# A change to a kernel

A Trainium2 kernel in raw Bass. Each change is traced through the code before it is run; then its result is given, and at the end why.

## The inputs

From the reference program:

~~~python
D_MODEL = 2048
BATCH = 1
SEQ = 512
DEPTH = 2
N_MEM = 256
Q_BLOCK = 128
RMS_EPS = 1e-6
NEG_INF = -1e30
MAX_POS_OFFSET = 1024
S5_WIDTH = 1024
S5_GROUP = 16
S5_GROUPS = S5_WIDTH // S5_GROUP
S5_STATE = 64
S5_DT_MIN = 1e-3
S5_DT_MAX = 1e-1
FOX_HEADS = 8
FOX_HEAD_DIM = 128
FOX_WIDTH = FOX_HEADS * FOX_HEAD_DIM
FOX_FORGET_BIAS = 2.0
MEM_HEADS = 4
MEM_HEAD_DIM = 128
MEM_WIDTH = MEM_HEADS * MEM_HEAD_DIM
MLA_HEADS = 8
MLA_Q_RANK = 512
MLA_KV_RANK = 512
MLA_NOPE = 128
MLA_ROPE = 64
MLA_V = 128
MLA_WIDTH = MLA_HEADS * MLA_V
ROPE_THETA = 10000.0
NSA_HEADS = 8
NSA_KV_GROUPS = 2
NSA_HEAD_DIM = 128
NSA_WIDTH = NSA_HEADS * NSA_HEAD_DIM
NSA_KV = NSA_KV_GROUPS * NSA_HEAD_DIM
NSA_CMP_LEN = 32
NSA_CMP_STRIDE = 16
NSA_CMP_HIDDEN = 256
NSA_SLC_BLOCK = 64
NSA_SLC_TOPK = 16
NSA_WINDOW = 512
FORCE_SCORE = 1e6
T5_BUCKETS = 32
T5_MAX_DIST = 1024
N_EVEN = (DEPTH + 1) // 2
N_ODD = DEPTH // 2
EVEN_IN = sum(EVEN_SPLITS)
ODD_IN = sum(ODD_SPLITS)
~~~

The reference program's inputs, by name, type and shape:

~~~text
x: float32 [1, 512, 2048]
mem: float32 [1, 256, 2048]
positions: int32 [1, 512]
norm_g: float32 [2, 2048]
mem_norm_g: float32 [2048]
final_norm_g: float32 [2048]
t5_table: float32 [32, 8]
w_out: float32 [2, 2560, 2048]
mem_w_kv: float32 [2, 2048, 1024]
even_w_in: float32 [1, 2048, 7176]
s5_lam_re: float32 [1, 64, 64]
s5_lam_im: float32 [1, 64, 64]
s5_log_dt: float32 [1, 64]
s5_b_re: float32 [1, 64, 64, 16]
s5_b_im: float32 [1, 64, 64, 16]
s5_c_re: float32 [1, 64, 16, 64]
s5_c_im: float32 [1, 64, 16, 64]
s5_d: float32 [1, 64, 16]
s5_w_glu: float32 [1, 1024, 1024]
fox_b_f: float32 [1, 8]
odd_w_in: float32 [1, 2048, 6744]
mla_g_cq: float32 [1, 512]
mla_g_ckv: float32 [1, 512]
mla_w_uq: float32 [1, 512, 1536]
mla_w_ukv: float32 [1, 512, 2048]
nsa_cmp_pe: float32 [1, 2, 32, 128]
nsa_cmp_w1: float32 [1, 2, 4096, 256]
nsa_cmp_w2: float32 [1, 2, 256, 128]
~~~

## The kernel

This version passes the check below. Parts that the changes do not touch are left out, as marked.

~~~python
import numpy as np
import math
from contextlib import ExitStack
import concourse.bass as bass
from concourse import mybir
F32 = mybir.dt.float32
F32R = mybir.dt.float32r
I32 = mybir.dt.int32
BF16 = mybir.dt.bfloat16
ACT = mybir.ActivationFunctionType
ALU = mybir.AluOpType
AX = mybir.AxisListType.X
ds = bass.ds
P = 128
D = 2048
T = 512
# ... lines 17 to 41 left out
def build(nc, a):
    x, mem = a["x"][0], a["mem"][0]
    out = a["out"][0]
    with ExitStack() as ctx:
        def sb(name, shape, dt=F32):
            return ctx.enter_context(nc.sbuf_tensor(name, shape, dt))
        def sem(name):
            return ctx.enter_context(nc.semaphore(name))
# ... lines 50 to 61 left out
        A = sb("A", [P, 40, T], F32R)
        stage = sb("stage", [P, 4, COLS])
        with nc.sbuf_tensor("S", [P, 16384], F32, side="right") as S:
            pass
        S_rounded = ctx.enter_context(nc.sbuf_tensor("S_rounded", [P, 16384], F32R, side="right"))
# ... lines 67 to 74 left out
        fast_sum, fast_act, fast_dve, fast_fin = sem("fast_sum"), sem("fast_act"), sem("fast_dve"), sem("fast_fin")
        w_hi = sem("w_hi")
        w_lo = sem("w_lo")
        slot_used = sem("slot_used")
        banks_free = sem("banks_free")
# ... lines 80 to 85 stand in the diff
        const_ok = sem("const_ok")
        gains_first = sem("gains_first")
        gnat = S[0:4 * KD, 16256:16384]
        rows_in = [sem(f"rows_in{t}") for t in range(4)]
        MEM_PIECES = [slice(0, 256), slice(256, 512), slice(512, 1024), slice(1024, 1536), slice(1536, 2048)]
# ... lines 91 to 110 left out
        def job(name, w, k_tiles, chunks, cols=COLS, nf=4, mode="F", n=T, hi=0, lo=16, to_stage=True, parts=None, turned=(), spc=None, pair=False):
            spc = spc or k_tiles // 2
            j = dict(name=name, w=w.rearrange("(k p) n -> p k n", p=P), spc=spc, chunks=chunks, cols=cols,
# ... lines 114 to 121 left out
            j["more_slots"] = PAIR_SLOTS - 2 * spc if pair else 0
            j["more_banks"] = PAIR_READS - 2 * nf if pair else 0
            j["more_done"] = PAIR_PRODUCTS - 2 * (nf - 1) if pair else 0
            count["slot"] += spc * chunks + j["more_slots"]
# ... lines 126 to 138 left out
        E2 = job("E2", w_even[:, 5120:5128], KD, 1, cols=8, nf=1, spc=1)
        last_free[:] = banks_of_e1
        GLU = job("GLU", a["s5_w_glu"][0], 8, 2, hi=32, lo=8, to_stage=False)
# ... lines 142 to 145 left out
        FAST = dict(slot0=count["slot"], stored0=count["stored"])
# ... lines 147 to 164 left out
        def sp_slot(sp, j, c, s, n, q, rounds, early, part0):
            if not early:
                sp.wait_ge(w_lo, n - 3)
            if j is O1L and s < RAW:
                sp.wait_ge(w_lo, O1L["slot0"])
# ... lines 170 to 187 left out
        def act_slot(act, j, n, q, rounds, early):
            halves = 0
            if isinstance(n, int):
                pairs = list(range(O1["slot0"] + O1["spc"], O1["slot0"] + 2 * O1["spc"])) + list(range(O2["slot0"], O2["slot0"] + O2["spc"]))
                halves = len([m for m in pairs if m <= n and m % RAW == n % RAW])
                halves -= len([m for m in range(FAST["slot0"], O1L["slot0"]) if m <= n and m % RAW == n % RAW])
            added = added_slots()
            if isinstance(n, int) and n in added:
                k = added.index(n)
                act.wait_ge(w_added[k % 2], 16 * (k // 2 + 1) + added_before(n))
            else:
                skipped = len([m for m in added if m < (n if isinstance(n, int) else j["slot0"]) and m % RAW == q])
                act.wait_ge(w_loaded[q], rounds * 16 + 16 * (1 + halves - skipped))
            if not early:
                act.wait_ge(slot_used, n - 3)
            if j is E2:
                nc.scalar.activation(gate_split(q, 0), gate_raw(q), ACT.Copy).then_inc(w_hi, 1)
                return
            nc.scalar.activation(wsp[:, q, 0, :, 0:j["cols"]], wraw[:, q, :, 0:j["cols"]], ACT.Copy).then_inc(w_hi, 1)
# ... lines 207 to 213 left out
        def pe_part(pe, j, c, s, n, q, free, bank, m0, m1, waits=True):
            turned = j["mode"] == "T" or (isinstance(c, int) and c in j["turned"])
            nf = j["nf"]
            for m in range(m0, m1):
                kk, f, i = m // (3 * nf), m // 3 % nf, m % 3
                if s == j["spc"] - 1 or (s == 0 and (j is OUT0A or j is OUT1A)):
# ... lines 220 to 234 left out
                if turned:
                    lhs = A[:, tile, o + f * P:o + f * P + P]
                    rhs = wsp[:, q, wp, kk, :]
                    dst = PS[:, bank + f, :]
                else:
                    lhs = wsp[:, q, wp, kk, f * P:f * P + min(P, j["cols"])]
                    rhs = A[:, tile, o:o + j["n"]]
                    dst = PS[0:min(P, j["cols"]), bank + f, 0:j["n"]]
                mm = nc.tensor.matmul(dst, lhs, rhs, start=(s == 0 and kk == 0 and i == 0),
                                      stop=(s == j["spc"] - 1 and kk == 1 and i == 2))
                if s == j["spc"] - 1 and kk == 1 and i == 2 and f < nf - 1:
                    mm.then_inc(bank_done, 1)
                if m == 6 * nf - 1:
                    mm.then_inc(slot_used, 1)
        def pe_slot(pe, j, c, s, n, q, free, bank=0):
            pe_part(pe, j, c, s, n, q, free, bank, 0, 6 * j["nf"])
        def chunk_slots(j, c):
            for s in range(j["spc"]):
                base = j["slot0"] + s
                if isinstance(c, int):
                    n = base + c * j["spc"] + (j["more_slots"] if c == 3 else 0)
                    yield s, n, n % RAW, n // RAW, n < RAW
                else:
                    assert j["spc"] % RAW == 0
                    yield s, c * j["spc"] + base, base % RAW, c * (j["spc"] // RAW) + base // RAW, False
# ... lines 260 to 262 left out
        def pe_free(j, c):
# ... lines 264 to 272 left out
            if j is GLU and c == 1:
                free[0] = E2["bank0"] + 1
            return free, second
        def pe_rows_last(pe, j, c, held, midway=None):
# ... lines 277 to 279 left out
            for f in range(4):
                for s, n, q, r, early in slots[-held:]:
                    if f == 0:
                        pe.wait_ge(w_lo, n + 1)
                    if f == 3 and s == j["spc"] - 1 and midway:
                        midway()
                    for m in range(6):
                        kk, i = m // 3, m % 3
                        wp, ap = ((0, j["hi"]), (0, j["lo"]), (1, j["hi"]))[i]
                        mm = nc.tensor.matmul(PS[:, 4 + f, :], A[:, ap + 2 * s + kk, f * P:f * P + P], wsp[:, q, wp, kk, :], start=False,
                                              stop=(s == j["spc"] - 1 and m == 5))
                    if f == 3:
                        mm.then_inc(slot_used, 1)
# ... lines 293 to 301 left out
        def pe_forget_gates(pe):
# ... lines 303 to 307 left out
            for kt in order:
                first, last = kt == order[0], kt == order[-1]
                for low in ((False, True) if first else (True, False)):
                    rows, ap = (8, E2["lo"]) if low else (16, E2["hi"])
# ... lines 312 to 315 left out
            mm.then_inc(slot_used, 1)
# ... lines 317 to 325 left out
        def dve_evac_rows(dve, j):
# ... lines 327 to 330 left out
            for f in range(4):
                dve.wait_ge(*((bank_done, j["done0"] + f + 1) if f < 3 else (slot_used, j["slot0"] + j["spc"])))
                dve.wait_ge(row_scales, 3)
                nc.vector.tensor_tensor(stage[:, f, 0:NMEM], PS[:, f, 0:NMEM], memB, ALU.mult).then_inc(banks_free, 1)
        def act_evac_cols(act, j):
            act.wait_ge(stored, 16 * j["stored0"])
            act.wait_ge(rows_ok, 1)
            for f in range(2):
                act.wait_ge(*((bank_done, j["done0"] + 1) if f < 1 else (slot_used, j["slot0"] + j["spc"])))
                nc.scalar.activation(stage[:, f, :], PS[:, f, :], ACT.Copy, scale=memR[:, f:f + 1]).then_inc(banks_free, 1)
            act_store(act, j, 0)
        def act_evac(act, j, c, func=ACT.Copy, scale=1.0):
            if not (isinstance(c, int) and c * 1 + j["stored0"] == 0):
                act.wait_ge(stored, c * 16 + j["stored0"] * 16)
            for f in range(j["nf"]):
                if f < j["nf"] - 1:
                    act.wait_ge(bank_done, c * (j["nf"] - 1) + (j["done0"] + f + 1))
                else:
                    act.wait_ge(slot_used, c * j["spc"] + (j["slot0"] + j["spc"]))
                n = j["n"] if j["mode"] == "F" else COLS
                rows, bank = (16, 4) if j is E2 else (min(P, j["cols"]), 6 if j is O2 else f)
                nc.scalar.activation(stage[0:rows, f, 0:n], PS[0:rows, bank, 0:n], func, scale=scale).then_inc(banks_free, 1)
# ... lines 353 to 361 left out
        def store_rows(j, c):
# ... lines 363 to 367 left out
            rows = lambda v: v.rearrange("(f p) t -> p f t", p=P)
# ... lines 369 to 449 left out
        def act_scale(act, v, t, cs):
            o, i, r = scaled_rows(v, t, cs)
            nc.scalar.activation(o, i, ACT.Copy, scale=r).then_inc(scale_act, 1)
# ... lines 453 to 468 left out
        def act_first(act, kk):
            j, (_, n, q, r, early) = plan[0], first_slots(plan[0])[0]
            act.wait_ge(w_loaded[q], 16)
            nc.scalar.activation(wsp[:, q, 0, kk, :], wraw[:, q, kk, :], ACT.Copy).then_inc(*((first_hi, 1) if kk == 0 else (w_hi, 1)))
# ... lines 473 to 550 left out
        def dve_tile(dve, v, k):
# ... lines 552 to 555 left out
            if k == 8 and v["k"] == 1:
                dve.wait_ge(slot_used, E0["slot0"])
# ... lines 558 to 560 left out
        def pe_tile(pe, v, k):
# ... lines 562 to 571 left out
            rows = scaled if v["k"] == 2 else hrows
# ... lines 573 to 626 left out
        def act_half_tile(act, v, h, k):
            bank, cs = half_bank(h, k)
            act.wait_ge(half_pe, 2 * h + k // 2 + 1)
            nc.scalar.activation(normed(v, k, False)[:, 256 * h:256 * h + 256], PS[:, bank, cs], ACT.Copy, scale=gcol[:, v["g"], k:k + 1]).then_inc(half_hi, 1)
# ... lines 631 to 636 left out
        def pe_half_slot(pe, j, s, h, kk):
# ... lines 638 to 648 left out
            if h == 1 and kk == 1:
                mm.then_inc(slot_used, 1)
# ... lines 651 to 877 left out
        def act_prep(act, s):
            if s == 5:
                act.wait_ge(prepT, 1)
                nc.scalar.activation(prm, PS[:, 4, 0:256].rearrange("p (k j) -> p k j", k=8), ACT.Copy).then_inc(prepE, 1)
            if s == 7:
                act.wait_ge(prepT, 2)
                for i in range(2):
                    for h in range(2):
                        for e in range(2):
                            src = PS[e * 64:e * 64 + 64, 4 + 2 * i + h, :].rearrange("p (j k c) -> p j k c", j=16, k=2)[:, :, e, :]
                            nc.scalar.activation(ct[e * 64:e * 64 + 64, i, 16 * h:16 * h + 16, :], src, ACT.Copy).then_inc(prepE, 1)
# ... lines 889 to 1106 left out
        def act_kt(act, m):
# ... lines 1108 to 1110 left out
            nc.scalar.activation(KT, PS[:, 7, 0:128], ACT.Copy).then_inc(kt_ev, 1)
# ... lines 1112 to 1114 left out
        def act_u(act, m):
            act.wait_ge(u_in, 32 * (m + 1))
            act.wait_ge(*((set_pe, 3 * m - 1) if m else (cprime, 7)))
            nc.scalar.activation(Ug.rearrange("p g (s c) -> p s g c", s=8), Un.rearrange("p s (g c) -> p s g c", g=4), ACT.Copy).then_inc(set_ev, 1)
        def act_set(act, m):
# ... lines 1120 to 1122 left out
            for i in range(2):
                nc.scalar.activation(WT[:, i], PS[:, 4 + i, :].rearrange("p (j q) -> p j q", j=4), ACT.Copy).then_inc(set_ev, 1)
# ... lines 1125 to 1127 left out
            nc.scalar.activation(US.rearrange("p (e k) n -> p k e n", e=2), PS[:, 6, :].rearrange("p (k e n) -> p k e n", k=4, e=2), ACT.Copy).then_inc(set_ev, 1)
# ... lines 1129 to 1137 left out
        def act_x(act, m):
# ... lines 1139 to 1141 left out
            nc.scalar.activation(BU, PS[:, 4, :].rearrange("p (i j n) -> p i j n", i=2, j=4), ACT.Copy).then_inc(x_ev, 1)
# ... lines 1143 to 1154 left out
        def act_y(act, m):
# ... lines 1156 to 1158 left out
            nc.scalar.activation(Yn.rearrange("p t (j c) -> p j t c", j=4), PS[:, 7, :].rearrange("p (j t c) -> p j t c", j=4, t=8),
                                 ACT.Copy).then_inc(yn_ev, 1)
# ... lines 1161 to 1167 left out
        def act_yt(act, m):
# ... lines 1169 to 1171 left out
            for late in range(2):
                src = PS[64 - 64 * late:128 - 64 * late, 4, :].rearrange("p (u e n) -> p u e n", u=4, e=2)
                nc.scalar.activation(yT.rearrange("p e n (u b) -> p b u e n", b=2)[:, late], src, ACT.Copy).then_inc(y_ev, 1)
# ... lines 1175 to 1229 left out
        def act_z(act, s):
# ... lines 1231 to 1238 left out
            if s in (6, 7):
# ... lines 1240 to 1242 left out
                nc.scalar.activation(A[:, 32 + k:36 + k, :], zS[:, k:k + 4, :], ACT.Copy).then_inc(zhi_ok, 1)
        def dve_z(dve, i):
            dve.wait_ge(gates_half, 1)
            for k in (2 * i, 2 * i + 1):
                dve.wait_ge(zhi_ok, 1 + k // 4)
                nc.vector.tensor_tensor(A[:, 8 + k, :], zS[:, k, :], A[:, 32 + k, :].bitcast(F32), ALU.subtract).then_inc(zlo_ok, 1)
# ... lines 1249 to 1252 left out
        def act_glu(act, c):
            for f in range(4):
                k = 4 * c + f
                act.wait_ge(*((bank_done, GLU["done0"] + 3 * c + f + 1) if f < 3 else (slot_used, GLU["slot0"] + 4 * (c + 1))))
# ... lines 1257 to 1259 left out
        def dve_glu(dve, c):
            for f in range(4):
                k = 4 * c + f
                dve.wait_ge(banks_free, GLU["bank0"] + k + 1)
# ... lines 1264 to 1269 left out
                nc.vector.tensor_copy(A[:, k, :], yvS[k % 2]).then_inc(mixs, 1)
                dve.wait_ge(mixs, 3 * k + 2)
                nc.vector.tensor_tensor(A[:, KM + k, :], yvS[k % 2], A[:, k, :].bitcast(F32), ALU.subtract).then_inc(mixs, 1)
# ... lines 1273 to 1309 left out
        X_BLOCK = {"P6": (1, 0), "P1": (0, 0), "P7": (0, 1)}
# ... lines 1311 to 1358 left out
        def act_x_high(act, j, i, p):
            if (i, p) in X_AFTER:
                act.wait_ge(slot_used, j["slot0"] + j["spc"] + X_AFTER[i, p])
            act.wait_ge(comb, comb_at(j, "s%d" % (5 - i), p))
            nc.scalar.activation(x_sum(i, False, p), x_temp(i, p), ACT.Copy).then_inc(comb_hi, 1)
# ... lines 1364 to 1391 left out
        def x_tile(j, product, kt, low):
            if product in X_BLOCK:
                rows, half = X_BLOCK[product]
# ... lines 1395 to 1397 left out
        def pe_pair(pe, j):
            for i, product, s, n, q, r in pair_slots(j):
# ... lines 1400 to 1414 left out
                mm.then_inc(slot_used, 1)
# ... lines 1416 to 1455 left out
        def act_half_high(act, product):
            i = HALF_OF[product]
            for p in range(2):
# ... lines 1459 to 1463 left out
                nc.scalar.activation(half_sum(product, False, p), half_temp(i, p), ACT.Copy).then_inc(comb_hi, 1)
# ... lines 1465 to 1506 left out
        def sp_fast(sp, e):
            for s in range(2):
                if e:
                    sp.wait_ge(w_lo, fast_slot(e - 1, "P2", s) + 1)
                else:
                    sp.wait_ge(w_lo, max(n for n in range(FAST["slot0"] - RAW, FAST["slot0"]) if n % RAW == 2 + s) + 1)
                sp_fast_load(sp, e, 0, 0, 1, s)
            for s in range(2):
                if e:
                    sp.wait_ge(w_lo, fast_slot(e - 1, "P7", s) + 1)
                else:
                    sp.wait_ge(w_lo, max(n for n in range(FAST["slot0"] - RAW, FAST["slot0"]) if n % RAW == s) + 1)
# ... lines 1519 to 1571 left out
        def fast_done(eng, e, product):
            eng.wait_ge(slot_used, fast_slot(e, product, 1) + 1)
        def act_fast_first(act, e):
# ... lines 1575 to 1577 left out
            nc.scalar.activation(fast_acc, fast_product(e, "P5"), ACT.Copy).then_inc(fast_act, 1)
        def act_fast_cross(act, e):
            fast_done(act, e, "P1")
            act.wait_ge(stored, 16 * (FAST["stored0"] + e))
            nc.scalar.activation(fast_out(0, 1), fast_product(e, "P1"), ACT.Copy).then_inc(fast_act, 1)
        def act_fast_finish(act, e):
            cc_ = FAST_CHUNKS[e][0]
            act.wait_ge(fast_dve, FAST_READS * (e + 1))
            if cc_ in (2, 3, 7):
                nc.scalar.activation(stage[:, :, :], stage[:, :, :], ACT.Copy, scale=INV_SQ).then_inc(fast_fin, 1)
# ... lines 1588 to 1639 left out
        def act_fast(act, e):
            for i in range(14):
# ... lines 1642 to 1660 left out
                act.wait_ge(slot_used, n - 3)
                nc.scalar.activation(fast_split(n % RAW, 0), fast_raw(FAST_RAW[product], s), ACT.Copy).then_inc(w_hi, 1)
# ... lines 1663 to 1679 left out
        def fast_moving(product, kt, low):
            if product in X_BLOCK:
                rows, half = X_BLOCK[product]
                return A[:, (16 if low else 0) + 8 * half + kt, 256 * rows:256 * rows + 256]
            return half_sum(product, low, kt // 4)[:, kt % 4, :]
        def fast_moving_both(product, kt):
            if product in X_BLOCK:
                rows, half = X_BLOCK[product]
# ... lines 1688 to 1725 left out
        def pe_fast(pe, e):
            for i in range(14):
# ... lines 1728 to 1734 left out
                mm.then_inc(slot_used, 1)
                if (e, i) in ((2, 0), (3, 3)):
                    pe_c_half(pe, e - 2)
        def dve_pair_read(dve, j, product, f):
# ... lines 1739 to 1741 left out
            dve.wait_ge(*((bank_done, j["done0"] + 3 + done + 1) if f == 0 else (slot_used, j["slot0"] + j["spc"] + end + 1)))
# ... lines 1743 to 1747 left out
        def dve_sums_and_pair(dve, j, h0):
            slots = list(chunk_slots(j, 0))
            dve.wait_ge(a_fin, (2 if j is OUT0B else MLA.done) + HEADS0)
            dve.wait_ge(slot_used, j["slot0"])
# ... lines 1752 to 1818 left out
        a_ld, a_vld, a_gl = [[sem(f"att_{n}{r}") for r in range(2)] for n in ("qk_in", "v_in", "gate_in")]
# ... lines 1820 to 1846 left out
        def num(b, k, c):
            return b * k + c
# ... lines 1849 to 1858 left out
        def pe_scores(pe, t, b, x):
# ... lines 1860 to 1862 left out
            if x % t.uph == 0:
                pe.wait_ge(t.ld[r], b * t.ld_inc + (t.ld_inc * (1 - t.b0) + t.ld0))
            wait(pe, t.ex, b, t.upp, x - 3)
            u["score"](pe, bank, r, b, x)
        def dve_max(dve, t, b, x):
# ... lines 1868 to 1870 left out
            dve.wait_ge(t.sc, num(b, t.upp, x + 1))
# ... lines 1872 to 1878 left out
        def act_exp(act, t, b, x):
            u = unit(t, x)
            w, c = u["w"], x % 4
            act.wait_ge(t.mx, num(b, t.upp, x + 1))
# ... lines 1883 to 1886 left out
        def dve_recip(dve, t, b, x):
            c = x % 4
            dve.wait_ge(t.ex, num(b, t.upp, x + 1))
            wait(dve, t.nr, b, t.upp, x - 3)
            nc.vector.reciprocal(stats[:, 12 + c:13 + c], stats[:, 8 + c:9 + c]).then_inc(t.rc, 1)
        def dve_norm_p(dve, t, b, x):
            u = unit(t, x)
            w, c = u["w"], x % 4
            dve.wait_ge(t.rc, num(b, t.upp, x + 1))
# ... lines 1896 to 1900 left out
        def pe_turn(pe, t, b, x):
            u = unit(t, x)
            pe.wait_ge(t.nr, num(b, t.upp, x + 1))
# ... lines 1904 to 1907 left out
        def act_turned(act, t, b, x):
            u = unit(t, x)
            n = u["nb"] * P
            act.wait_ge(t.tr, num(b, t.upp, x + 1))
            wait(act, t.pv, b, t.upp, x - 1)
            nc.scalar.activation(t.pt[x % 2][:, 0:n], PS[:, TB[x % 2], 0:n], ACT.Copy).then_inc(t.ev, 1)
        def pe_values(pe, t, b, x):
# ... lines 1915 to 1917 left out
            if x % t.uph == 0:
                if t.vt:
                    pe.wait_ge(t.vte, num(b, 2, h0 + 1 + t.v0))
                wait(pe, t.fin0, b, 2, h0 - 1)
            pe.wait_ge(t.ev, num(b, t.upp, x + 1))
# ... lines 1923 to 1930 left out
        def pe_vt(pe, t, b, x):
# ... lines 1932 to 1937 left out
            else:
                pe.wait_ge(t.vte, num(b, 2, h + k + t.v0))
# ... lines 1940 to 1942 left out
        def act_vt(act, t, b, x):
# ... lines 1944 to 1947 left out
            act.wait_ge(t.vtp, num(b, 2, h + k + 1 + t.v0))
            nc.scalar.activation(t.v[r][:, k, :, :], PS[:, OB[r], :].rearrange("p (j d) -> p j d", j=4), ACT.Copy).then_inc(t.vte, 1)
        def dve_finish(dve, t, b, h, part):
            r = h % 2
            tile = num(b, 2, t.tile0 + h)
            if part == 0:
                dve.wait_ge(t.pv, num(b, t.upp, t.uph * (h + 1)))
# ... lines 1955 to 1957 left out
            if part == 1:
                dve.wait_ge(t.fin0, num(b, 2, h + 1))
                nc.vector.tensor_copy(A[:, ds(tile, 1), :], t.tmp[r].unsqueeze(1)).then_inc(t.fin1, 1)
            if part == 2:
                dve.wait_ge(t.fin1, num(b, 2, h + 1))
# ... lines 1963 to 2022 left out
        def act_att(act, t):
            def body(b, xs, tail=False):
                first = isinstance(b, int) and b == t.b0
# ... lines 2026 to 2042 left out
        def pool_mla(pool, t):
            def gate(r, head, row):
                wait(pool, t.fin0, *head)
                pool.dma_start(t.inp[r][-1], yO[ds(num(*row) * P + 4096, P), :]).then_inc(t.gl[r], 16)
            gate(0, (t.b0, 2, -1), (t.b0, 2, -2 * t.b0))
# ... lines 2048 to 2052 left out
            for b in range(t.b0 + 1, t.b0 + t.pairs):
                h = 2 * (b - t.b0)
# ... lines 2055 to 2062 left out
                gate(1, (b, 2, -2), (b, 2, -1 - 2 * t.b0))
# ... lines 2064 to 2070 left out
                gate(0, (b, 2, -1), (b, 2, -2 * t.b0))
            gate(1, (t.b0 + t.pairs, 2, -2), (t.b0 + t.pairs, 2, -1 - 2 * t.b0))
        def causal_mask(bank, w):
            return nc.tensor.matmul(bank[:, w - P:w], identR[:, :], masknegR[:, :], start=False, stop=True)
        ORDER = (3, 0, 2, 1)
        def blocks(score, v, bias=None, gate=None, full=None):
            return [dict(i=i, w=full or (i + 1) * P, nb=(full or (i + 1) * P) // P, score=score(i), v=v, bias=bias, gate=gate,
                         first=True, last=True) for i in ORDER]
# ... lines 2079 to 2086 left out
        def pe_ukv_last(pe, m0, m1):
            first = UKV["bank0"] + 12
            for m in range(m0, m1):
                f, s, kk, i = m // 12, m // 6 % 2, m // 3 % 2, m % 3
                n = UKV["slot0"] + 3 * UKV["spc"] + s
# ... lines 2092 to 2096 left out
                mm = nc.tensor.matmul(PS[:, UKV_BANK[f], :], wsp[:, n % RAW, wp, kk, f * P:f * P + P], A[:, ap + 2 * s + kk, :],
# ... lines 2098 to 2100 left out
                if f == 3 and m % 6 == 5:
                    mm.then_inc(slot_used, 1)
        def act_ukv_last(act, f):
            if f == 0:
                act.wait_ge(stored, 16 * (UKV["stored0"] + 3))
            act.wait_ge(*((bank_done, UKV["done0"] + 9 + f + 1) if f < 3 else (slot_used, UKV["slot0"] + 4 * UKV["spc"])))
            nc.scalar.activation(stage[:, f, :], PS[:, UKV_BANK[f], :], ACT.Copy).then_inc(banks_free, 1)
# ... lines 2108 to 2151 left out
        def seq_fill(pe, t, m0, m1):
            j = t.fill
            while m0 < m1:
                slot = m0 // 24
                c, s = slot // j["spc"], slot % j["spc"]
                n = j["slot0"] + slot
# ... lines 2158 to 2160 left out
                if c == 0 and t.l == 1 and m0 % 24 == 0:
                    pe.wait_ge(MLA.fin, MLA.done - 6 + 2 * s)
                pe_part(pe, j, c, s, n, n % RAW, pe_free(j, c)[0], 0, m0 - 24 * slot, m2 - 24 * slot)
                m0 = m2
        def seq_split(eng, slot_fn, t, slots):
            j = t.fill
            for slot in slots:
                n = j["slot0"] + slot
# ... lines 2169 to 2183 left out
        def seq_scores(pe, t, x):
# ... lines 2185 to 2187 left out
            if u["k"] == 0:
                pe.wait_ge(a_ld[u["r"]], t.ld0[0] + u["ld"])
            if x >= 2:
                pe.wait_ge(a_ex, U - 1)
            elif x == 0:
                pe.wait_ge(*((a_ex, U) if t.l else (banks_free, GLU["bank0"] + 8)))
# ... lines 2194 to 2201 left out
        def seq_values(pe, t, x):
            u, U = t.units[x], t.u0 + x
            if u["k"] == 0:
                pe.wait_ge(a_vld[u["r"]], t.vld0 + u["vld"])
                pe.wait_ge(a_fin0, t.h0 + u["H"])
            pe.wait_ge(a_ev, U + 1)
            i = u["i"]
            for j_ in range(u["nb"]):
# ... lines 2210 to 2215 stand in the diff
                seq_resid(act, t, x)
                seq_split(act, lambda e, n, q, r: act_slot(e, t.fill, n, q, r, False), t, t.splits.get(x, ()))
                if 0 <= x - LT < len(t.units):
# ... lines 2219 to 2224 stand in the diff
            j = t.fill
            for c, e in enumerate(t.chunk_end):
                if x == e + 3 + 2 * t.l:
                    act_store(act, j, c)
                if x == e + 6 + 5 * t.l and c < 3:
# ... lines 2230 to 2233 left out
        def seq_turned(act, t, x):
# ... lines 2235 to 2239 left out
            nc.scalar.activation(seqT[x % 2][:, 0:n], PS[:, 6, 0:n], ACT.Copy).then_inc(a_ev, 1)
# ... lines 2241 to 2248 left out
        def dve_seq(dve, t):
            j = t.fill
            late = t.adds.get(t.steps, t.adds.get(t.steps + 1)) == (3, 3)
            for x in range(t.steps + 3):
                if late and x == t.steps:
                    seq_add(dve, t, 3, 3)
                if x - LV in t.end:
                    seq_finish(dve, t, t.end.index(x - LV))
                if x in t.adds and not (late and t.adds[x] == (3, 3)):
                    seq_add(dve, t, *t.adds[x])
                seq_split(dve, lambda e, n, q, r: dve_slot(e, j, n, q), t, t.splits.get(x - 1, ()))
                if x < len(t.units):
# ... lines 2261 to 2266 stand in the diff
                dve.wait_ge(resid_in, 16 * (4 * t.l + c + 1))
            if f < 3:
                dve.wait_ge(bank_done, 3 * c + j["done0"] + f + 1)
            else:
                dve.wait_ge(slot_used, j["slot0"] + 4 * (c + 1))
# ... lines 2272 to 2296 left out
        def seq_finish(dve, t, H):
# ... lines 2298 to 2304 left out
            nc.vector.tensor_copy(A[:, 8 + H, :], seqO[r]).then_inc(a_fin1, 1)
            dve.wait_ge(a_fin1, G + 1)
            nc.vector.tensor_tensor(A[:, KM + 8 + H, :], seqO[r], A[:, 8 + H, :].bitcast(F32), ALU.subtract).then_inc(a_fin, 1)
        def pool_seq(pool, t, early=0):
            def qk(H):
# ... lines 2310 to 2313 left out
                t.units[t.start[H]]["load_qk"](pool, a_ld[H % 2])
# ... lines 2315 to 2322 left out
            if early == 1:
                qk(0)
                return
            n = len(t.start)
            for H in range(n):
                if H == 0 and early == 0:
                    qk(0)
                if H == 0 and n > 1:
                    v(0)
                    qk(1)
# ... lines 2333 to 2335 left out
                if H + 1 < n:
                    qk(H + 1)
# ... lines 2338 to 2341 left out
        seqT = [s_tile(4096 + 512 * r) for r in range(2)]
        seqO = [s_tile(5120 + 512 * r) for r in range(2)]
        def head_units(H, units, **head):
            ld, vld = head.pop("ld"), head.pop("vld")
            out_ = []
# ... lines 2347 to 2359 stand in the diff
                qk = S[:, 8192 + 1536 * r:9216 + 1536 * r].rearrange("p (s t) -> p s t", s=2)
                pool.dma_start(qk, yE[2048:4096, :].rearrange("(s r) t -> r s t", s=2)[h * P:(h + 1) * P, :, :]).then_inc(s_, 16)
                pool.dma_start(cumB[r], cumD[h:h + 1, :].broadcast_to([P, T])).then_inc(s_, 16)
            def load_v(pool, s_):
                pool.dma_start(seqV[r][:, 0, :, :], vE[:, h * P:(h + 1) * P].rearrange("(j p) d -> p j d", p=P)).then_inc(s_, 16)
            return head_units(h, [dict(i=i, w=(i + 1) * P, nb=i + 1, score=score(i), ready=1, at=0, v=lambda j_: seqV[r][:, 0, j_, :], bias=cumB[r][:, 0:(i + 1) * P],
                                       gate=None, first=True, last=True) for i in ORDER], ld=32 * (h // 2 + 1), vld=16 * (h // 2 + 1), vn=1,
                              out_gate=g, gate_rows=yE[5120 + h * P:5248 + h * P, :], load_qk=load_qk, load_v=load_v)
        def mem_head(l, h, y, q_row, g_row, ld0, vld0):
# ... lines 2369 to 2381 left out
            return head_units(H, [dict(i=i, w=NMEM, nb=2, score=score(i), ready=1, at=0, v=lambda j_: v[:, j_, :], bias=None, gate=None, first=True, last=True)
                                  for i in ORDER], ld=ld0 + 32 * (h // 2 + 1), vld=vld0 + 16 * (h // 2 + 1), vn=1,
# ... lines 2384 to 2428 left out
        def pool_t5_rows(pool):
            pool.wait_ge(slot_used, O1L["slot0"])
# ... lines 2431 to 2437 left out
        def dve_t5_start(dve, i):
# ... lines 2439 to 2444 left out
            for e in range(4):
                h = slice(32 * e, 32 * e + 32)
                nc.vector.tensor_copy(dB[i][h, 8 * e:8 * e + 8], dS[i][h, :]).then_inc(t5_step, 1)
            if i < 2:
                dve.wait_ge(t5_step, 6 + 8 * i)
                for e in range(4):
                    h = slice(32 * e, 32 * e + 32)
                    nc.vector.tensor_tensor(dS[i + 1][h, :], dS[i][h, :], dB[i][h, 8 * e:8 * e + 8], ALU.subtract).then_inc(t5_step, 1)
        def dve_t5_at(dve):
            dve.wait_ge(const_in, 6 * 16)
            dve.wait_ge(slot_used, O1L["slot0"])
            for e in range(4):
                h = slice(32 * e, 32 * e + 32)
# ... lines 2458 to 2470 left out
        def pe_t5(pe, n0):
            for n in range(n0, n0 + 2):
# ... lines 2473 to 2483 left out
                for j_ in range(4):
                    rows = slice(32 * j_, 32 * j_ + 32)
                    mm = nc.tensor.matmul(bank[rows, w - P:w], identB[:, rows], mixB[:, 112 - 16 * g:240 - 16 * g], start=False, stop=True)
                mm.then_inc(t5_pe, 1)
        def act_t5_row(act, n):
# ... lines 2489 to 2495 left out
            nc.scalar.activation(rowS[n % 2][:, 0:w], bank[:, 0:w], ACT.Copy).then_inc(t5_row, 1)
            nc.scalar.activation(rowS[n % 2][:, w:w + w // 16 - 1], bank[:, 31:w:16], ACT.Copy).then_inc(t5_row, 1)
# ... lines 2498 to 2507 left out
        w1A = [A[:, 20 + 4 * r:24 + 4 * r, :].rearrange("p k t -> p (k t)").rearrange("p (l h) -> p l h", l=8) for r in range(2)]
# ... lines 2509 to 2540 left out
        def pool_w1(pool, n):
            if n >= 2:
                pool.wait_ge(w1_used, n - 1)
            else:
                pool.wait_ge(slot_used, O2["slot0"] + 4 + 2 * n)
# ... lines 2546 to 2593 left out
        def dve_cn_high(dve, half):
            dve.wait_ge(slot_used, O1L["slot0"])
            for k in range(4 * half, 4 * half + 4):
                dve.wait_ge(cn_step, cn_at(k, False))
                nc.vector.tensor_copy(A[:, 32 + k, :], cS[k]).then_inc(cn_step, 1)
        def dve_cn_low(dve, i):
            dve.wait_ge(slot_used, O2["slot0"] + 1 + i)
            for k in (2 * i, 2 * i + 1):
                dve.wait_ge(cn_step, cn_at(k, True))
                nc.vector.tensor_tensor(A[:, k, :], cS[k], A[:, 32 + k, :].bitcast(F32), ALU.subtract).then_inc(cn_ok, 1)
# ... lines 2604 to 2609 left out
        def act_c(act, i):
            if i == 0:
                act.wait_ge(c_in, 32)
                act.wait_ge(slot_used, fast_slot(len(FAST_CHUNKS) - 1, "P2", 1) + 1)
# ... lines 2614 to 2647 left out
        def act_tail(act):
# ... lines 2649 to 2651 left out
            for g in range(29):
                if g - 1 in T5_HOOK:
                    act_t5_pair(act, T5_HOOK.index(g - 1))
# ... lines 2655 to 2669 left out
                if g in (17, 19, 21):
                    act_evac(act, UQ, (g - 17) // 2, ACT.Copy, MLA.scale)
# ... lines 2672 to 2684 left out
        def dve_tail(dve):
# ... lines 2686 to 2691 left out
            for g in range(28):
# ... lines 2693 to 2705 left out
                if g == 3:
                    dve_t5_pair(dve, T5_HOOK.index(2) + 2)
# ... lines 2708 to 2722 left out
                if g != 3 and g - 1 in T5_HOOK[:-2]:
                    dve_t5_pair(dve, T5_HOOK.index(g - 1) + 2)
            dve_c2(dve)
        def pe_tail(pe, g):
            if g in T5_HOOK:
                pe_t5(pe, 2 * T5_HOOK.index(g))
            if g in W1_HOOK:
                pe_w1(pe, W1_HOOK.index(g))
# ... lines 2731 to 2765 left out
        def act_w1_out(act, k):
            act.wait_ge(w1_used, 4 * k + 4)
            nc.scalar.activation(hidS[:, k, :], PS[:, 6 + k, 0:256], ACT.Copy).then_inc(w1_out, 1)
# ... lines 2769 to 2778 left out
            mm.then_inc(cmp2_pe, 1)
        def mla_score(i):
            def score(pe, bank, r, b, x):
                w = (i + 1) * P
# ... lines 2783 to 2789 stand in the diff
            return score
        MLA = Att("mla", 8, blocks(mla_score, lambda r, j_: MLA.v[r][:, 0, j_, :]), 0, 8, 0, 4, 5120, (2,), 192.0 ** -0.5)
# ... lines 2792 to 2803 stand in the diff
            act.wait_ge(rope_ok, h + 3)
            if h >= 2:
                act.wait_ge(MLA.sc, MLA.upp * MLA.b0 + MLA.uph * (h - 1))
# ... lines 2807 to 2813 stand in the diff
            return h if 1 < h < t.heads else None
        MLA.inp[0] = [s_tile(10752), s_tile(12288), s_tile(13312), s_tile(9216)]
        qa, qb = s_tile(11776), s_tile(12800)
        angS, turnS = s_tile(13824), s_tile(14336)
# ... lines 2818 to 2852 left out
            nc.scalar.activation(cosR, cosR, ACT.Sin, scale=-1.0, bias=half_pi).then_inc(rope_tab, 1)
        def pool_turn(pool, n):
            nc.gpsimd.tensor_tensor(qa, qa, cosR, ALU.mult).then_inc(rope_c, 1)
            nc.gpsimd.tensor_tensor(qb, qb, sinR, ALU.mult).then_inc(rope_c, 1)
            pool.wait_ge(rope_c, n * 2 + 2)
# ... lines 2858 to 2864 stand in the diff
            pool_rotary(pool, lambda e, o, n: quD[ds(h * 192 + (192 * e + P + o), n), :], rope_ld)
        def pool_rotary_turn(pool, h):
            pool.wait_ge(rope_ld, h * 48 + 96)
            pool_turn(pool, h // 2 + 1)
        def mla_qkv(pool, h, r, s_):
# ... lines 2870 to 2873 left out
            pool.dma_start(MLA.inp[r][0], quD[ds(h * 192, P), :]).then_inc(s_, 16)
# ... lines 2875 to 2878 left out
        a_tiles = lambda k, n: A[:, k:k + n, :].rearrange("p k t -> p (k t)").bitcast(F32)
        nsaK0 = A[:, 16:20, :].rearrange("p k t -> p (k t)").bitcast(F32)
# ... lines 2881 to 2886 left out
        def nsa_head(h):
# ... lines 2888 to 2911 left out
            for i in ORDER:
# ... lines 2913 to 2943 left out
        QUARTERS = [slice(COLS * c, COLS * c + COLS) for c in range(4)]
# ... lines 2945 to 2952 left out
        def dve_last_row(dve, t):
            col = slice(t, t + 1)
            dve.wait_ge(*((bank_done, OUT1B["done0"] + OUT1B["more_done"] + 9 + t + 1) if t < 3 else (slot_used, OUT1B["slot0"] + OUT1B["more_slots"] + 4 * OUT1B["spc"])))
# ... lines 2956 to 2971 left out
        def act_last_row(act, t):
# ... lines 2973 to 2976 left out
            for c in range(2):
                v = hrows[:, t, QUARTERS[c]]
                nc.scalar.activation(v, v, ACT.Copy, scale=inv[:, t:t + 1]).then_inc(fin_act, 1)
# ... lines 2980 to 2990 left out
        def _(sp):
# ... lines 2992 to 2995 left out
            for j in plan[1:]:
# ... lines 2997 to 2999 left out
                for c0, c1, _ in j["parts"]:
                    if j["spc"] % RAW == 0 and c1 - c0 > 2:
# ... lines 3002 to 3013 left out
        def _(pool):
# ... lines 3015 to 3095 left out
            mla_qkv(pool, 0, 0, MLA.ld[0])
# ... lines 3097 to 3099 left out
            mla_qkv(pool, 1, 1, MLA.ld[1])
            pool_cmp_out(pool)
            pool_mla(pool, MLA)
            pool.wait_ge(slot_used, OUT1A["slot0"])
# ... lines 3104 to 3106 left out
            pool.wait_ge(MLA.fin, MLA.done)
            pool_seq(pool, SEQ1, 2)
            pool.wait_ge(a_fin, MLA.done + HEADS0)
# ... lines 3110 to 3115 left out
        def _(act):
# ... lines 3117 to 3140 left out
            for m in range(10):
                act_chunk(act, E1, m + (S5C - 2), lambda: act_evac(act, E1, m + (S5C - 3), ACT.Silu if m in (8, 9) else ACT.Copy, INV_SQ if m in (2, 3) else 1.0), act_s5(act, m))
            act_chunk(act, E1, 11, lambda: act_evac(act, E1, 10, ACT.Copy, INV_SQ), lambda s: act_z(act, s))
            act_split(act, E2, 0)
            act_split(act, GLU, 0)
            act_evac(act, E1, 11, ACT.Silu)
            act_split(act, GLU, 1)
            act_split(act, GLU, 2)
            act_evac(act, E2, 0)
            act_split(act, GLU, 3)
            act_chunk(act, GLU, 1, lambda: None)
            act_forget(act)
# ... lines 3153 to 3158 stand in the diff
            act_sqrt_ahead(act)
            act_split(act, O1, 0)
            act_split(act, O1, 1)
            act_row_square(act, NORMS[2], 0)
            act_row_square(act, NORMS[2], 1)
            act_row_root(act, NORMS[2], 0)
            act_scale(act, NORMS[2], 1, slice(0, 512))
# ... lines 3166 to 3170 left out
            act_scale(act, NORMS[2], 3, slice(0, 512))
# ... lines 3172 to 3189 left out
            act_att(act, MLA)
# ... lines 3191 to 3197 left out
        def _(pe):
# ... lines 3199 to 3201 left out
            for j in plan[1:4]:
                pe_chunk(pe, j, 0, lambda s: pe_early(pe, plan.index(j), s))
# ... lines 3204 to 3213 left out
            pe_chunk(pe, GLU, 0, lambda s: pe.wait_ge(zlo_ok, 2 * s + 4) if s < 3 else None)
            pe_chunk(pe, GLU, 1)
            pe.wait_ge(banks_free, GLU["bank0"] + 4)
# ... lines 3217 to 3247 left out
            pe_att(pe, MLA)
            pe.wait_ge(MLA.fin0, 2 * MLA.b0 + 7)
            pe_seq(pe, SEQ1)
            pe_chunk_of_heads(pe, OUT1B, MLA.done)
# ... lines 3252 to 3254 left out
        def _(dve):
# ... lines 3256 to 3287 left out
            dve_split(dve, GLU, 0)
            dve_split(dve, GLU, 1)
            dve_z(dve, 0)
            dve_z(dve, 1)
            dve_split(dve, GLU, 2)
            dve_z(dve, 2)
            dve_split(dve, GLU, 3)
            dve_z(dve, 3)
            dve_chunk(dve, GLU, 1)
            dve_forget(dve)
            split0 = lambda e, n, q, r: dve_slot(e, OUT0A, n, q)
            dve_glu(dve, 0)
# ... lines 3300 to 3305 stand in the diff
            dve_split(dve, O1, 0)
            dve_split(dve, O1, 1)
            dve_out_row(dve, OUT0B, 3, 16, 0)
            dve_out_row(dve, OUT0B, 3, 16, 1)
            dve_row_root(dve, NORMS[2], 0)
            dve_scale(dve, NORMS[2], 0, slice(0, 512))
# ... lines 3312 to 3318 left out
            dve_scale(dve, NORMS[2], 2, slice(0, 512))
# ... lines 3320 to 3335 left out
            dve_att(dve, MLA)
# ... lines 3337 to 3363 left out
~~~

## The check

Each version is built for the chip and then run in the instruction-level simulator with its race detector on. The run must end, and the outputs must be finite and agree with the reference within bounds. A version can fail by a data race, a semaphore race, a deadlock, NaN or inf, wrong values, a read of memory that it has not written, or a refusal by the build. The simulator fills memory that was never written with NaN and refuses most reads of bytes that still belong to an earlier tile.

## Change 1, to the kernel above

~~~diff
--- before.py
+++ after.py
@@ -80,6 +80,8 @@
         bank_done = sem("bank_done")
         stored = sem("stored")
         ident_ok = sem("ident_ok")
+        rot_high, rot_low = sem("operand_high"), sem("operand_low")
+        FOX_SPLITS = 16
         mask_ok = sem("mask_ok")
         gains_in = sem("gains_in")
         gains_pe, gains_ok = sem("gains_pe"), sem("gains_ok")
@@ -2210,6 +2212,7 @@
                 mm = nc.tensor.matmul(PS[:, 7, i * P:i * P + P], u["v"](j_), seqT[x % 2][:, j_ * P:j_ * P + P],
                                       start=(j_ == 0 and u["first"]), stop=(j_ == u["nb"] - 1 and u["last"]))
             mm.then_inc(a_pv, 1)
+        FOX_AHEAD = 2
         def act_seq(act, t):
             seq_resid_load(act, t, 0)
             for x in range(t.steps):
@@ -2219,6 +2222,8 @@
                     seq_turned(act, t, x - LT)
                 if x < len(t.units):
                     seq_exp(act, t, x)
+                if not t.l and x + FOX_AHEAD in t.start[1:8]:
+                    act_fox_high(act, t.start.index(x + FOX_AHEAD))
             for x in range(t.steps, t.steps + 6):
                 seq_resid(act, t, x)
         def seq_resid(act, t, x):
@@ -2261,6 +2266,8 @@
                     seq_max(dve, t, x)
                 if 0 <= x - 1 < len(t.units):
                     seq_norm(dve, t, x - 1)
+                if not t.l and x + FOX_AHEAD in t.start[1:8]:
+                    dve_fox_low(dve, t.start.index(x + FOX_AHEAD))
         def seq_add(dve, t, c, f):
             j = t.fill
             if f == 0:
@@ -2347,13 +2354,33 @@
             for k, u in enumerate(units):
                 out_.append(dict(u, H=H, r=H % 2, k=k, ld=ld, vld=vld, vn=head["vn"], **{n: head[n] for n in ("out_gate", "gate_rows", "load_qk", "load_v")}))
             return out_
+        foxH = [[A[:, 14 + r, :], A[:, 34 + r, :]] for r in range(2)]
+        def fox_operands(h):
+            o = 8192 + 1536 * (h % 2)
+            return [(S_rounded[:, o + 512 * i:o + 512 * i + 512], foxH[h % 2][i]) for i in range(2)]
+        def act_fox_high(act, h):
+            act.wait_ge(a_ld[h % 2], 32 * (h // 2 + 1))
+            if h == 0:
+                act.wait_ge(slot_used, GLU["slot0"] + 2 * GLU["spc"])
+            for whole, high_ in fox_operands(h):
+                nc.scalar.activation(high_, whole.bitcast(F32), ACT.Copy).then_inc(rot_high, 1)
+        def dve_fox_low(dve, h):
+            dve.wait_ge(rot_high, 2 * h + 2)
+            for whole, high_ in fox_operands(h):
+                nc.vector.tensor_tensor(whole, whole.bitcast(F32), high_.bitcast(F32), ALU.subtract).then_inc(rot_low, 1)
         def fox_head(h):
             r = h % 2
             q, k, g = [S[:, 8192 + 1536 * r + 512 * i:8704 + 1536 * r + 512 * i] for i in range(3)]
             def score(i):
                 def run(pe, bank):
                     w = (i + 1) * P
-                    nc.tensor.matmul(bank[:, 0:w], q[:, i * P:i * P + P], k[:, 0:w], start=True, stop=False)
+                    (q_low, q_high), (k_low, k_high) = fox_operands(h)
+                    rows = slice(i * P, i * P + P)
+                    if i == ORDER[0]:
+                        pe.wait_ge(rot_low, 2 * h + 2)
+                    nc.tensor.matmul(bank[:, 0:w], q_high[:, rows], k_high[:, 0:w], start=True, stop=False)
+                    nc.tensor.matmul(bank[:, 0:w], q_low[:, rows], k_high[:, 0:w], start=False, stop=False)
+                    nc.tensor.matmul(bank[:, 0:w], q_high[:, rows], k_low[:, 0:w], start=False, stop=False)
                     return causal_mask(bank, w)
                 return run
             def load_qk(pool, s_):
@@ -2783,7 +2810,7 @@
                 q, k = MLA.inp[r][0], MLA.inp[r][1]
                 nc.tensor.matmul(bank[:, 0:w], q[:, i * P:i * P + P], k[:, 0:w], start=True, stop=False)
                 if x % 4 == 0:
-                    pe.wait_ge(rot_low, num(b, 2, x // 4 + 2 - 2 * MLA.b0))
+                    pe.wait_ge(rot_low, FOX_SPLITS + num(b, 2, x // 4 + 2 - 2 * MLA.b0))
                 for part in range(2):
                     nc.tensor.matmul(bank[:, 0:w], rotQ[r][:, i * P:i * P + P], rotK[part][:, 0:w], start=False, stop=False)
                 causal_mask(bank, w).then_inc(MLA.sc, 1)
@@ -2792,12 +2819,11 @@
         MLA.ld_inc = 32
         qrS, krS = s_tile(10240), s_tile(11264)
         rotQ, rotK = [A[:, 8 + e, :] for e in range(2)], [A[:, 10 + part, :] for part in range(2)]
-        rot_high, rot_low = sem("rot_high"), sem("rot_low")
         def act_rot_keys(act):
             act.wait_ge(rope_ok, 2)
             nc.scalar.activation(rotK[0], krS, ACT.Copy).then_inc(rot_high, 1)
         def dve_rot_keys(dve):
-            dve.wait_ge(rot_high, 1)
+            dve.wait_ge(rot_high, FOX_SPLITS + 1)
             nc.vector.tensor_tensor(rotK[1], krS, rotK[0].bitcast(F32), ALU.subtract).then_inc(rot_low, 1)
         def act_rot(act, h):
             half = slice(64 * (h % 2), 64 * (h % 2) + 64)
@@ -2807,7 +2833,7 @@
             nc.scalar.activation(rotQ[h % 2][half, :], qrS[half, :], ACT.Copy).then_inc(rot_high, 1)
         def dve_rot(dve, h):
             half, other = [slice(64 * e, 64 * e + 64) for e in (h % 2, 1 - h % 2)]
-            dve.wait_ge(rot_high, h + 2)
+            dve.wait_ge(rot_high, FOX_SPLITS + h + 2)
             nc.vector.tensor_tensor(rotQ[h % 2][other, :], qrS[half, :], rotQ[h % 2][half, :].bitcast(F32), ALU.subtract).then_inc(rot_low, 1)
         def rot_at(t, b, x):
             h = 2 * (b - t.b0) + {1: 1, 6: 2}.get(x, -100)
@@ -2858,7 +2884,7 @@
         def pool_sum(pool, dst, e, h=0):
             half = slice(64 * e, 64 * e + 64)
             if h >= 2:
-                pool.wait_ge(rot_low, h)
+                pool.wait_ge(rot_low, FOX_SPLITS + h)
             nc.gpsimd.tensor_tensor(dst[half, :], qa[half, :], qb[half, :], ALU.add).then_inc(rope_ok, 1)
         def pool_rotary_load(pool, h):
             pool.wait_ge(rope_ok, h + 2)
@@ -3153,6 +3179,7 @@
             act_glu(act, 0)
             seq_split(act, lambda e, n, q, r: act_slot(e, OUT0A, n, q, r, False), SEQ0, range(2))
             act_glu(act, 1)
+            act_fox_high(act, 0)
             act_seq(act, SEQ0)
             act_sums_and_pair(act, OUT0B, NORMS[2])
             act_chunk(act, OUT0B, 3, lambda: None, lambda s: act_square_part(act, NORMS[2], s - 2) if s in (3, 4) else None)
@@ -3300,6 +3327,7 @@
             seq_split(dve, split0, SEQ0, (0, 1))
             dve_glu(dve, 1)
             dve_att_start(dve)
+            dve_fox_low(dve, 0)
             dve_seq(dve, SEQ0)
             dve_sums_and_pair(dve, OUT0B, 16)
             dve_chunk(dve, OUT0B, 3, lambda s: dve_after_pair(dve, OUT0B, s))
~~~

### Trace

1. The diff, in order.
 - `rot_high, rot_low` become `operand_high`/`operand_low`, created early, with `FOX_SPLITS = 16`.
 - `FOX_AHEAD = 2`; `act_seq` gains `act_fox_high` after `seq_exp`.
 - `dve_seq` gains `dve_fox_low` after `seq_norm`.
 - `foxH` takes A tiles 14, 15, 34, 35; `fox_operands` views q and k through `S_rounded`; the fox score becomes three F32R products and the mask.
 - The waits in `mla_score`, `dve_rot_keys`, `dve_rot` and `pool_sum` gain 16; the old semaphore creation is removed.
 - Head 0 is split before `act_seq` and before `dve_seq`.

2. Semaphore totals. Each call of `act_fox_high` increments `rot_high` twice, and each `dve_fox_low` increments `rot_low` twice. Head 0 is called explicitly. Heads 1 to 7 come from `x + FOX_AHEAD in t.start[1:8]`; with four units a head from `ORDER`, the starts are 4, 8, ..., 28, so x is 2, 6, ..., 26. Eight heads times two is 16, equal to `FOX_SPLITS`. The guard `not t.l` keeps layer 1 out. If the list places fox heads first, `index` returns the head number; `A[:, 8 + H, :]` and the slice `[1:8]` agree with that.

3. Do the MLA waits still match? Keys: `rot_high` becomes 17, and the wait is `FOX_SPLITS + 1` = 17. Head h of MLA raises it to 18 + h, and `dve_rot` waits 16 + h + 2. `rot_low` after the keys is 17 and after head h is 18 + h. `mla_score` at x = 0 of the first pair waits 16 + 2b0 + 2 - 2b0 = 18, which is keys and head 0. `pool_sum` for h = 2 waits 18, meaning head 0 consumed. Every printed wait carries the offset. `rot_high` is raised only by ACT and `rot_low` only by DVE, so no two engines can satisfy one wait in different ways.

4. Who wrote the A tiles last, and who still reads them? `GLU` has `hi=32, lo=8` over 8 k-tiles, so it reads A 32..39 and 8..15, including all four new tiles. `act_fox_high(0)` waits `slot_used` at `GLU["slot0"] + 2 * GLU["spc"]`, the end of both GLU chunks. Matmuls finish in program order by the Trainium skill's TensorE page, so that increment covers every GLU read. The writers `act_z` and `dve_z` come before through those matmuls. Head 1 takes tiles 15 and 35 later on the same ACT queue, under the same wait.

5. Does the sequence itself write these tiles? `seq_finish` writes `A[:, 8 + H, :]` and `A[:, KM + 8 + H, :]`. KM is on a left-out line; a 20-tile mix (8 S5, 8 fox, 4 memory) over the 40 tiles gives 20. Head 6 then writes 14 and 34, head 7 writes 15 and 35. Head 6 uses `foxH[0]`, tiles 14 and 34: exactly its own operands. Its finish follows its value products, which follow its scores on PE. Head 7 pairs with tiles 15 and 35 in the same way, and no later fox head returns to either pair. Heads 0 to 5 finish into 8..13 and 28..33. The GLU results lie in A 0..7 and KM + 0..7, that is 20..27. No overlap with live operands appears.

6. Reuse of a pair by head h after head h - 2. For h = 2, ACT writes tiles 14 and 34 at x = 6, after `seq_exp(6)`. Head 0's last score is unit 3. The exponential of unit 6 needs its maximum, which needs score 6, issued later on PE than score 3. For h = 7, x = 26 against last reader unit 23. The write-after-read is ordered through PE and DVE.

7. In-place low halves in S. `dve_fox_low` reads and writes the same 512 columns with identical access patterns, so each element is read at its own place. DVE waits `rot_high` 2h + 2, so both ACT reads are complete, and ACT itself waited `a_ld` at 32(h // 2 + 1), the two 16-count DMAs of `load_qk`. For h = 0 and 1 that is 32, for h = 7 it is 128; this matches `ld=`. The slot starts 8192 + 1536r, q then k, as in the load; the gate third is untouched. PE waits `rot_low` 2h + 2 at `i == ORDER[0]`, i = 3, which is the head's first unit, so both operands are complete for all four.

8. Can the next DMA into the slot overtake the low halves? The pool's wait before `load_qk` is on left-out lines. It must already order the reload after PE reads q and k of the earlier head, because the old products read those same bytes. The new products are in the same score, before its returned and signalled mask matmul, and DVE's writes precede them.

9. Operand legality. The four operands are F32R, produced by ACT and DVE instructions writing into F32R tensors. Both DVE inputs start at partition 0. `start=True` is on the first product only, then two additions and the mask with `stop=True`: one group per bank, within 512 columns. Products high·high, low·high and high·low are the ones that the weight jobs form (`i` in 0..2), so the missing low·low term is small.

10. Is there a wait cycle? For h = 1: PE score 4 waits `rot_low` 4; DVE gives it at step 2 after `seq_max(2)` and `seq_norm(1)`; ACT supplies `rot_high` 4 after `seq_exp(2)`, needing score 2. All are earlier than score 4. For h = 7 the shift is the same: score 28 needs step 26. At the start, score 0 needs both explicit calls, which precede the sequence loops, and ACT needs only the GLU slots and load 0. The remaining risk is the pool: ACT now needs load h at step 4h - 2, where PE needed it at 4h. If a left-out pool wait needed a finish falling in those two steps, the engines would lock. The printed `qk(H + 1)` in iteration H loads a head ahead, and reuse needs head h - 2, whose last score is unit 4h - 5. No printed line makes a cycle.

11. Weighing. The counts, offsets and tile choices agree. The riskiest new access is ACT's write of A 14 and 34, live GLU operands until the `slot_used` wait closes them; reuse is closed by `seq_exp`. The unseen pool waits are the only open place, and nothing shown turns them into a fault. The forecast is a pass.

Verdict before the run: it passes the check (chance of passing: 80 in 100).

### Result

The version read memory that it had not written, or went out of bounds.

~~~text
RuntimeError: Attempt to read data for sbuf tensor S_rounded (id: 11) accessed memory that's potentially conflicting with
  - S (line 64, 
~~~

## Trying a fix

The message, cut after "(line 64,", refuses a read through `S_rounded` (id 11) of bytes that belong to `S`, the tensor made on line 64. Both names cover the same 16384 columns. `load_qk` writes q and k through `S[:, 8192 + 1536 * r:9216 + 1536 * r]`. The new `fox_operands` views those columns only as `S_rounded`, so `whole.bitcast(F32)` in `act_fox_high` reads them under a name that has not written them. `dve_fox_low` repeats the slip, because nothing writes through `S_rounded` before its read. A repair can read the loaded values through `S` and keep `S_rounded` for the low halves, which DVE writes and PE then reads as F32R. Handing out both views in `fox_operands` mends both readers without new space.

~~~diff
--- before.py
+++ after.py
@@ -2358,15 +2358,15 @@
         def fox_operands(h):
             o = 8192 + 1536 * (h % 2)
-            return [(S_rounded[:, o + 512 * i:o + 512 * i + 512], foxH[h % 2][i]) for i in range(2)]
+            return [(S[:, o + 512 * i:o + 512 * i + 512], S_rounded[:, o + 512 * i:o + 512 * i + 512], foxH[h % 2][i]) for i in range(2)]
         def act_fox_high(act, h):
             act.wait_ge(a_ld[h % 2], 32 * (h // 2 + 1))
             if h == 0:
                 act.wait_ge(slot_used, GLU["slot0"] + 2 * GLU["spc"])
-            for whole, high_ in fox_operands(h):
-                nc.scalar.activation(high_, whole.bitcast(F32), ACT.Copy).then_inc(rot_high, 1)
+            for whole, low_, high_ in fox_operands(h):
+                nc.scalar.activation(high_, whole, ACT.Copy).then_inc(rot_high, 1)
         def dve_fox_low(dve, h):
             dve.wait_ge(rot_high, 2 * h + 2)
-            for whole, high_ in fox_operands(h):
-                nc.vector.tensor_tensor(whole, whole.bitcast(F32), high_.bitcast(F32), ALU.subtract).then_inc(rot_low, 1)
+            for whole, low_, high_ in fox_operands(h):
+                nc.vector.tensor_tensor(low_, whole, high_.bitcast(F32), ALU.subtract).then_inc(rot_low, 1)
         def fox_head(h):
             r = h % 2
@@ -2375,5 +2375,5 @@
                 def run(pe, bank):
                     w = (i + 1) * P
-                    (q_low, q_high), (k_low, k_high) = fox_operands(h)
+                    (_, q_low, q_high), (_, k_low, k_high) = fox_operands(h)
                     rows = slice(i * P, i * P + P)
                     if i == ORDER[0]:
~~~

ACT and DVE now read q and k through `S`, the name that the DMA wrote, and PE reads low halves through `S_rounded`, the name that DVE wrote. The next load writes through `S` again before any read through it. Addresses, counts and waits do not change. The new risk is one DVE instruction that reads and writes the same bytes under two names. Left-out pool waits and users of A tiles 14, 15, 34 and 35 may hide a second fault; a pass is likely. Chance of passing: 82 in 100.

The patched version passed the check.

The run confirms that reading q and k through `S` ends the refusal; the patched version was not run on a chip. Addresses, waits and products are unchanged, so only the check is quieted, and nothing is given up. "nothing writes through `S_rounded` before its read" is false from head 2 on: the split of head h - 2 did, before the reload. The destination in `load_qk` may have been another place to mend. The DVE hunk was not tested alone.

## Why change 1 failed

The deciding rule is about ownership: the simulator gives bytes to the tensor that last wrote them and refuses most reads under another name. The overlay comes from the `with` block that ends in `pass`, after which the second tensor takes the same side. In the passing kernel, load and score shared one name. On the chip side the `a_ld` wait orders load before read and both names reach the same bytes, so only the checker objects.

The trace in hindsight. Step 7 went wrong. It wrote "The slot starts 8192 + 1536r, q then k, as in the load", and took equal column numbers for a legal read, without comparing the tensors.

The printed lines to compare were the two `nc.sbuf_tensor` calls, the return of `fox_operands` and the opening `qk = S[...` of `load_qk`. The old score's `q, k, g = [S[...` showed that the passing code kept a single name. Step 9 looked at F32R as a dtype and missed that choosing it had also changed the tensor.

Step 11 called the unseen pool waits "the only open place", while this place stood open; the patched version passes with those waits as they were. Step 5's KM of 20 was inferred, not printed; the failure does not turn on it. The semaphore totals in steps 2 and 3 recount correctly.

To carry over. When a change moves a read to another tensor that overlays the same bytes, check that the last write of those bytes before the read, by a DMA or by an engine, goes through that same tensor, since this simulator refuses most such reads even where address and order are right.
